# A change to a kernel

A Trainium2 kernel in Tile. Each change is traced through the code before it is run; then its result is given, and at the end why.

## The inputs

From the reference program:

~~~python
D_MODEL = 2048
BATCH = 1
SEQ = 256
DEPTH = 1
CHUNK = 64
MEM_LEN = 256
D_MIX = D_MODEL
D_POOL = D_MIX // 2
POOL_WINDOWS = (2, 4, 8, 16)
N_POOL_GROUPS = len(POOL_WINDOWS)
POOL_GROUP = D_POOL // N_POOL_GROUPS
D_GLA = D_MIX - D_POOL
GLA_HEADS = 4
GLA_DV = D_GLA // GLA_HEADS
GLA_DK = GLA_DV // 2
D_GLA_K = GLA_HEADS * GLA_DK
GLA_GATE_RANK = 16
GLA_GATE_TEMP = 16.0
XATTN_HEADS = 4
XATTN_HEAD_DIM = D_MODEL // XATTN_HEADS
D_FF = ((8 * D_MODEL // 3 + 255) // 256) * 256
RMS_EPS = 1e-6
IN_SPLITS = (D_POOL,
             D_POOL + D_GLA_K,
             D_POOL + 2 * D_GLA_K,
             D_POOL + 2 * D_GLA_K + D_GLA,
             D_POOL + 2 * D_GLA_K + 2 * D_GLA)
IN_COLS = D_POOL + 2 * D_GLA_K + 2 * D_GLA + GLA_GATE_RANK
kernel_name = "hymba_pool_gla_macaron_memxattn"
_drawn_inputs = setup_inputs
def setup_inputs(seed: int = 0) -> dict:
    key = jax.random.key(seed)
    ks = jax.random.split(key, 32)
    def dense(k, shape, fan_in):
        return jax.random.normal(k, shape, jnp.float32) * (fan_in ** -0.5)
    def gain(k, shape):
        return 1.0 + 0.02 * jax.random.normal(k, shape, jnp.float32)
    L = DEPTH
    return {
        "x": jax.random.normal(ks[0], (BATCH, SEQ, D_MODEL), jnp.float32),
        "mem": jax.random.normal(ks[1], (BATCH, MEM_LEN, D_MODEL), jnp.float32),
        "ffn1_norm": gain(ks[2], (L, D_MODEL)),
        "ffn1_w_gate": dense(ks[3], (L, D_MODEL, D_FF), D_MODEL),
        "ffn1_w_up": dense(ks[4], (L, D_MODEL, D_FF), D_MODEL),
        "ffn1_w_down": dense(ks[5], (L, D_FF, D_MODEL), D_FF),
        "mix_norm": gain(ks[6], (L, D_MODEL)),
        "w_in": dense(ks[7], (L, D_MODEL, IN_COLS), D_MODEL),
        "pool_w": dense(ks[8], (L, N_POOL_GROUPS, POOL_GROUP, POOL_GROUP), POOL_GROUP),
        "pool_scale": 1.0 + 0.1 * jax.random.normal(ks[9], (L, D_POOL), jnp.float32),
        "gla_w_a2": dense(ks[10], (L, GLA_GATE_RANK, D_GLA_K), GLA_GATE_RANK),
        "gla_b_a": 0.1 * jax.random.normal(ks[11], (L, D_GLA_K), jnp.float32),
        "gla_head_norm": gain(ks[12], (L, D_GLA)),
        "w_out": dense(ks[13], (L, D_MIX, D_MODEL), D_MIX),
        "xattn_norm": gain(ks[14], (L, D_MODEL)),
        "mem_norm": gain(ks[15], (L, D_MODEL)),
        "xattn_w_q": dense(ks[16], (L, D_MODEL, D_MODEL), D_MODEL),
        "xattn_w_kv": dense(ks[17], (L, D_MODEL, 2 * D_MODEL), D_MODEL),
        "xattn_w_o": dense(ks[18], (L, D_MODEL, D_MODEL), D_MODEL),
        "ffn2_norm": gain(ks[19], (L, D_MODEL)),
        "ffn2_w_gate": dense(ks[20], (L, D_MODEL, D_FF), D_MODEL),
        "ffn2_w_up": dense(ks[21], (L, D_MODEL, D_FF), D_MODEL),
        "ffn2_w_down": dense(ks[22], (L, D_FF, D_MODEL), D_FF),
        "final_norm": gain(ks[23], (D_MODEL,)),
    }
def setup_inputs(seed=0):
    import zlib
    import numpy as np
    out = dict(_drawn_inputs(seed))
    spreads = {}
    factors = {'ffn1_norm': 5.649,
     'mix_norm': 3.272,
     'gla_b_a': 3.692,
     'gla_head_norm': 8.0,
     'xattn_norm': 8.0,
     'mem_norm': 8.0,
     'ffn2_norm': 21.445,
     'final_norm': 8.263}
    for name, (base, spread) in spreads.items():
        noise = np.random.default_rng([zlib.crc32(name.encode()), seed]).standard_normal(out[name].shape)
        drawn = base * np.exp(spread * noise) if base else spread * noise
        out[name] = __import__('jax').numpy.asarray(drawn.astype(out[name].dtype))
    for name, factor in factors.items():
        out[name] = (out[name] * factor).astype(out[name].dtype)
    return out
~~~

## The kernel

This version passes the check below. Parts that the changes do not touch are left out, as marked.

~~~python
from contextlib import ExitStack
import concourse.bass as bass
import concourse.tile as tile
from concourse import mybir
from concourse.masks import make_identity
F32 = mybir.dt.float32
F32R = mybir.dt.float32r
AF = mybir.ActivationFunctionType
ALU = mybir.AluOpType
AX = mybir.AxisListType
PSUM = bass.MemoryType.PSUM
P = 128
D = 2048
S = 256
M = 256
FF = 5632
KT = D // P
NB = 512
CH = 64
H = 4
DK = 128
DV = 256
EPS = 1e-6
XHD = D // H
WINDOWS = (2, 4, 8, 16)
PAD = 16
G_FFN1, G_MIX, G_X, G_MEM, G_FFN2, G_PS, G_HN, G_BA, G_END = 0, 16, 32, 48, 64, 80, 88, 96, 100
class Stream:
    AHEAD = 2
    RAW = 3
    FIRST = 4
    def __init__(self):
        self.items = []
        self.units = []
        self.pending = []
    def _flush(self):
        due = [f for n, f in self.pending if n <= 0]
        self.pending = [(n, f) for n, f in self.pending if n > 0]
        self.items += [(None, f) for f in due]
    def op(self, f, after=0):
        self.pending.append((after, f))
        self._flush()
    def unit(self, load, f, split=None, prepare=None):
        self.items.append((len(self.units), f))
        self.units.append((load, split, prepare))
        self.pending = [(n - 1, h) for n, h in self.pending]
        self._flush()
    def emit(self, load, prepare, split):
        done, w, late = -1, {}, []
        for u, f in self.items:
            if u is None:
                f()
                continue
            ahead = min(u, 1) if u < self.FIRST else self.AHEAD
            while done < min(u + ahead, len(self.units) - 1):
                done += 1
                while late:
                    late.pop(0)()
                if done + 1 < len(self.units):
                    prepare(done + 1, self.units[done + 1][2])
                w[done], rest = split(done, self.units[done][1])
                def finish(done=done, rest=rest):
                    if rest:
                        rest()
                    if done + self.RAW < len(self.units):
                        load(done + self.RAW)
                if rest:
                    late.append(finish)
                else:
                    finish()
            f(*w.pop(u))
def build(ctx, tc, I, out):
    nc = tc.nc
    st = Stream()
    head = ctx.enter_context(tc.tile_pool(name="head", bufs=1))
    main = ctx.enter_context(tc.tile_pool(name="main", bufs=1))
    wpool = ctx.enter_context(tc.tile_pool(name="wpool", bufs=1))
    const = ctx.enter_context(tc.tile_pool(name="const", bufs=1))
    tmp = ctx.enter_context(tc.tile_pool(name="tmp", bufs=1))
    psum = ctx.enter_context(tc.tile_pool(name="psum", bufs=4, space=PSUM))
    scope = {"stack": None}
    def open_scope(name, shared=None):
        def f():
            scope["shared"] = shared or {}
            scope["stack"] = ExitStack()
            scope["pool"] = scope["stack"].enter_context(
                tc.tile_pool(name=name, bufs=1, reuse_waits="tile")
            )
        return f
    def close_scope():
        scope["stack"].close()
        scope["stack"] = None
    def ptile(name):
        return psum.tile([P, 2, NB], F32, tag="ps", name=name)
    def four(ps):
        return ps.rearrange("p a (b c) -> p (a b) c", c=S)
    cnt = [0]
    def uid(s):
        cnt[0] += 1
        return f"{s}{cnt[0]}"
    def ctile():
        return scope["pool"].tile([P, 2, S], F32, tag="c", name=uid("c"), bufs=2)
    def ttile():
        return scope["pool"].tile([P, 2, S], F32, tag="t", name=uid("t"), bufs=3)
    LINE = 32
    def whole_lines(pool, shape, dt, tag, name, bufs=1):
        n = 1
        for s in shape[1:]:
            n *= s
        t = pool.tile([shape[0], -(-n // LINE) * LINE], dt, tag=tag, name=name, bufs=bufs)[:, :n]
        if len(shape) == 3:
            t = t.rearrange("p (a b) -> p a b", b=shape[2])
        elif len(shape) == 4:
            t = t.rearrange("p (a b c) -> p a b c", b=shape[2], c=shape[3])
        return t
    def ctl(name, shape):
        return whole_lines(const, shape, F32, name, name)
    ident = head.tile([P, P], F32, tag="ident", name="ident")
    make_identity(nc, ident)
    ones = const.tile([P, P], F32, tag="ones", name="ones")
# ... lines 121 to 130 left out
    dram = ctx.enter_context(tc.tile_pool(name="dram", bufs=1, space=bass.MemoryType.DRAM))
    X = [dram.tile([S, 2 * NB], F32, tag=f"X{b}", name=f"X{b}") for b in range(2)]
    xs = main.tile([P, KT, 2, S], F32R, tag="xs", name="xs")
    ys = main.tile([P, KT, 2, S], F32R, tag="ys", name="ys")
    def gcol(i):
        return gains[:, i : i + 1]
    def bc(r, n=2):
        return r.unsqueeze(1).to_broadcast([P, n, r.shape[1]])
    def f32(ap):
        return ap.bitcast(F32)
    def spare_transposes(n):
        ps = ptile(uid("pwarm"))
        for _ in range(n):
            nc.tensor.transpose(ps[:, 0, :P], ident, ident)
    def rsqrt(dst, sums, n, w):
# ... lines 146 to 151 left out
        if w == 1:
            nc.vector.tensor_scalar(
                out=v, in0=v, scalar1=dst, scalar2=r, op0=ALU.mult, op1=ALU.add
            )
        else:
            nc.vector.tensor_tensor(out=v, in0=v, in1=dst, op=ALU.mult)
            nc.vector.tensor_tensor(out=v, in0=v, in1=r, op=ALU.add)
        return nc.vector.reciprocal(out=dst, in_=v)
    def diagonal(col):
        d = scope["pool"].tile([P, P], F32, tag="diag", name=uid("diag"), bufs=4)
        nc.vector.tensor_scalar_mul(d, ident, col)
        return d
    def spread(ps, t, d):
        nc.tensor.matmul(ps[:, t * P : (t + 1) * P], ones, d, start=True, stop=True)
    def split_scaled(dst, kt, src, scale):
        hi = nc.scalar.activation(dst[:, kt, 0, :], src, AF.Copy, scale=scale)
        lo = nc.vector.scalar_tensor_tensor(
            out=dst[:, kt, 1, :], in0=src, scalar=scale, in1=f32(dst[:, kt, 0, :]),
            op0=ALU.mult, op1=ALU.subtract,
        )
        return hi, lo
    latest = {}
    def in_turn(engine, f):
        if engine in latest:
            with tc.issue_after(latest[engine].ins):
                latest[engine] = f()
        else:
            latest[engine] = f()
    def behind_weights(f):
        with tc.issue_after(latest["vector"].ins), tc.issue_after(latest["scalar"].ins):
            return f()
    def among_weights(f):
        scalar, vector = behind_weights(f)
        latest["vector"] = vector
        if scalar is not None:
            latest["scalar"] = scalar
    def split_weights(hi, lo, src):
        in_turn("scalar", lambda: nc.scalar.copy(hi, src))
        in_turn("vector", lambda: nc.vector.tensor_tensor(
            out=lo, in0=src, in1=f32(hi), op=ALU.subtract
        ))
    def split(hi, lo, src):
        high = nc.scalar.copy(hi, src)
        return high, nc.vector.tensor_tensor(out=lo, in0=src, in1=f32(hi), op=ALU.subtract)
    def split_pair(dst, kt, src):
        split(dst[:, kt : kt + 2, 0, :], dst[:, kt : kt + 2, 1, :], src)
    def row_squares(src, c):
        for h in range(2):
            j = tmp.tile([P, S], mybir.dt.bfloat16, tag="q", name=uid("q"))
            nc.scalar.activation(j, src[h], AF.Square, accum_out=ss[:, h, c : c + 1])
    diag, rows = {}, {}
    def finish_norm(n, spread_too=True):
        nc.vector.tensor_reduce(out=sums, in_=ss[:, :, :n], axis=AX.X, op=ALU.add)
        done = rsqrt(Rcol, sums, D, 2)
        if spread_too:
            diag["R"] = [diagonal(Rcol[:, t : t + 1]) for t in range(2)]
        return done
    def spread_norm():
        ps = ptile(uid("ps"))
        for t in range(2):
            spread(ps[:, 0, :], t, diag["R"][t])
        R = rows["R"] = scope["pool"].tile([P, S], F32, tag="R", name=uid("R"))
        nc.vector.tensor_copy(R, ps[:, 0, :S])
    def joined(ps, dst, scale=None, first=False):
        c = ctile()
        nc.scalar.copy(c, ps[:, :, S:])
        add = nc.vector.tensor_tensor(out=dst, in0=ps[:, :, :S], in1=c, op=ALU.add)
        if first:
            latest["vector"] = add
        if scale is not None:
            nc.vector.tensor_tensor(out=dst, in0=dst, in1=bc(scale), op=ALU.mult)
    def block_a(srcs, act, evict, delays=(0, 1)):
        n_k = 4 * len(srcs)
        held = {}
        def unit(gi):
            def fn(wh, wl):
# ... lines 228 to 230 left out
                for kk in range(4):
# ... lines 232 to 234 left out
                    for n in range(4):
# ... lines 236 to 241 left out
                        for i, (o, w, x) in enumerate(parts):
                            nc.tensor.matmul(
                                o, w, x, start=k == 0 and i == 0, stop=last and i == 1
                            )
            return fn
# ... lines 247 to 250 left out
    def products(ps, act, k, h, wh, wl, first, last):
        tok = slice(h * P, (h + 1) * P)
        parts = [(act[:, k, 0, tok], wh), (act[:, k, 0, tok], wl), (act[:, k, 1, tok], wh)]
        for i, (a, w) in enumerate(parts):
            nc.tensor.matmul(ps, a, w, start=first and i == 0, stop=last and i == 2)
    def block_t(srcs, act, evict, delays=(0, 0), amid=None):
        n_k = 2 * len(srcs)
        held = {}
        def unit(gi):
            def fn(wh, wl):
                if gi == 0:
                    held["ps"] = [ptile(uid("pt")) for _ in range(2)]
                wh, wl = (w.rearrange("p (k j n) -> p k j n", j=2, n=NB) for w in (wh, wl))
                quarters = [(j, kk) for j in range(2) for kk in range(2)]
                if amid is not None and gi == 0:
                    quarters.sort(key=lambda q: q[1])
                for n, (j, kk) in enumerate(quarters):
                    if amid is not None and n == (1 if gi else 2):
                        amid(gi)
                    k = 2 * gi + kk
                    for h in range(2):
                        products(held["ps"][j][:, h, :], act, k, h, wh[:, kk, j], wl[:, kk, j],
                                 k == 0, k == n_k - 1)
            return fn
        for gi, src in enumerate(srcs):
            st.unit(src, unit(gi))
        for j in range(2):
            st.op(lambda j=j: evict(j, held["ps"][j]), delays[j])
    def jtile():
        return tmp.tile([P, NB], F32, tag="j", name=uid("j"))
    class Sums:
        def __init__(self, name, act, pairs, over):
            self.name, self.act, self.pairs, self.over = name, act, pairs, over
        def make(self, g):
            act, i = self.act, self.pairs.index(g)
            n = 3 if self.over else 4
            if i == 0:
                self.tile = scope["pool"].tile(
                    [P, len(self.pairs), 2, n, P], F32R, tag=self.name, name=uid(self.name)
                )
            a, k = jtile(), slice(2 * g, 2 * g + 2)
            nc.vector.tensor_tensor(
                out=a.rearrange("p (k s) -> p k s", k=2), in0=f32(act[:, k, 0, :]),
                in1=f32(act[:, k, 1, :]), op=ALU.add,
            )
            a = a.rearrange("p (n s) -> p n s", n=4)
            p11, p21, p12, p22 = (a[:, m] for m in range(4))
            nc.vector.tensor_tensor(out=p11, in0=p11, in1=p21, op=ALU.subtract)
            nc.vector.tensor_tensor(out=p21, in0=p22, in1=p21, op=ALU.subtract)
            nc.vector.scalar_tensor_tensor(
                out=p22, in0=p11, scalar=-1.0, in1=p22, op0=ALU.mult, op1=ALU.subtract
            )
            nc.vector.tensor_tensor(out=p12, in0=p12, in1=p22, op=ALU.add)
            done = split(self.tile[:, i, 0], self.tile[:, i, 1], a[:, 4 - n :])
            if self.over:
                done = split(act[:, 2 * g, 0, P:], act[:, 2 * g, 1, P:], p11)
            return done
        def parts(self, g):
            i, n = self.pairs.index(g), 3 if self.over else 4
            t = [[self.tile[:, i, p, m] for p in range(2)] for m in range(n)]
            return [[self.act[:, 2 * g, p, P:] for p in range(2)]] + t if self.over else t
    def seven_tile(tag, n, dt, u, bufs):
        name = f"{tag}{u}"
        tag, size, bufs = scope["shared"].get(tag, (tag, n, bufs))
        return scope["pool"].tile([P, size], dt, tag=tag, name=name, bufs=bufs)[:, :n]
    def add_weights(u, raw):
        t = seven_tile("T", 4 * NB, F32, u, 1)
        w = raw.rearrange("p (b n) -> p b n", n=NB)
        v = t.rearrange("p (b n) -> p b n", n=NB)
        for o, a, b in (
            (v[:, 0:2], w[:, 1:3], w[:, 0:1].to_broadcast([P, 2, NB])),
            (v[:, 2], v[:, 0], w[:, 2]),
            (v[:, 3], v[:, 2], w[:, 3]),
        ):
            in_turn("vector", lambda: nc.vector.tensor_tensor(out=o, in0=a, in1=b, op=ALU.add))
        return t
    def split_seven(u, raw, t):
        th, tl = (
            wpool.tile([P, 4 * NB], F32R, tag=n, name=f"{n}{u}", bufs=st.AHEAD + 1)
            for n in ("wh", "wl")
        )
        r = [seven_tile(n, 3 * NB, F32R, u, 2) for n in ("xh", "xl")]
        split_weights(*r, raw[:, NB:])
        split_weights(th, tl, t)
        parts = [x.rearrange("p (b n) -> p b n", n=NB) for x in (th, tl, *r)]
        return [parts], None
    def seven(banks, act, sums, g, fresh, ends, weights):
        th, tl, rh, rl = weights
        k0, k1, lo, hi = 2 * g, 2 * g + 1, slice(0, P), slice(P, S)
# ... lines 340 to 349 left out
        for n in order:
            (a, b), wh, wl = table[n]
            for j, (x, w) in enumerate(((a, wh), (a, wl), (b, wh))):
                nc.tensor.matmul(
                    banks[n], x, w, start=n in fresh and j == 0, stop=n in ends and j == 2
                )
    def block_s(srcs, act, sums, order, evict, merge=None, sevens=None):
        sevens = [g for g in order if g in (sevens or sums.pairs)]
        held, seen = {"banks": {}}, set()
        def banks(*names):
            t = ptile(uid("pt"))
            for i, n in enumerate(names):
                held["banks"][n] = t[:, i]
            return t
        def open_whole():
            if "ps" not in held:
                c = banks("P2", "P4")
                held["ps"] = (banks("P3", "P0"), c)
        def open_parts():
            held["parts"] = (banks("P1", "P6"), banks("P7", "P5"))
        names = {(1, 0): "P2", (1, 1): "P4", (0, 0): "P3", (0, 1): "P0"}
        def unit_s(g):
            def fn(weights):
                if g == sevens[0]:
                    open_parts()
                open_whole()
                fresh = {f"P{i}" for i in range(1, 8)} - seen
                seen.update(fresh)
                ends = ("P1", "P5", "P6", "P7") if g == sevens[-1] else ()
                seven(held["banks"], act, sums, g, fresh, ends, weights)
            return fn
        def unit_p(g):
            def fn(wh, wl):
                open_whole()
                wh, wl = (w.rearrange("p (k j n) -> p k j n", j=2, n=NB) for w in (wh, wl))
                for j in (1, 0):
                    for h in range(2):
                        n = names[j, h]
                        for kk in range(2):
                            products(held["banks"][n], act, 2 * g + kk, h, wh[:, kk, j],
                                     wl[:, kk, j], n not in seen and kk == 0,
                                     g == order[-1] and kk == 1)
                        seen.add(n)
            return fn
        def combine():
            e = held["e"] = scope["pool"].tile([P, 4, NB], F32, tag="sg", name=uid("sg"), bufs=2)
            a, b = held["parts"]
            nc.scalar.copy(e[:, 0], a[:, 0])
            nc.vector.tensor_tensor(out=e[:, 3], in0=a[:, 1], in1=e[:, 0], op=ALU.add)
            nc.vector.tensor_tensor(
                out=e[:, 1:3], in0=b, in1=e[:, 3:4].to_broadcast([P, 2, NB]), op=ALU.add
            )
            nc.vector.tensor_tensor(out=e[:, 3], in0=b[:, 1], in1=e[:, 1], op=ALU.add)
            if merge is not None:
                merge(e[:, 2:4], e[:, 0:2])
        def join(j):
            if merge is not None:
                evict(j, held["ps"][j])
                return
            e = held["e"][:, 0:2] if j else held["e"][:, 2:4]
            nc.vector.tensor_tensor(
                out=e, in0=held["ps"][j], in1=e, op=ALU.add if j else ALU.subtract
            )
            evict(j, e)
        for g in order:
            if g in sevens:
                st.unit(srcs[g], unit_s(g), split_seven, add_weights)
                if g == sevens[-1]:
                    st.op(combine)
            else:
                st.unit(srcs[g], unit_p(g))
        for j in (1, 0):
            st.op(lambda j=j: join(j))
    def block_b(srcs, act, evict, delay=0):
        n_k = 4 * len(srcs)
        held = {}
        def unit(gi):
            def fn(wh, wl):
                if gi == 0:
                    held["ps"] = ptile(uid("pb"))
                wh, wl = (w.rearrange("p (k n) -> p k n", n=NB) for w in (wh, wl))
                for kk in range(4):
                    k = 4 * gi + kk
                    for h in range(2):
                        products(held["ps"][:, h, :], act, k, h, wh[:, kk], wl[:, kk],
                                 k == 0, k == n_k - 1)
            return fn
        for gi, src in enumerate(srcs):
            st.unit(src, unit(gi))
        st.op(lambda: evict(held["ps"]), delay)
    def wload(dst, w, k0, n, n0, cols=NB):
        nc.sync.dma_start(
            dst, w[k0 * P : (k0 + n) * P, n0 : n0 + cols].rearrange("(k p) n -> p k n", p=P)
        )
    def wblock(w, n0, k0=0, nk=KT):
        def src(k):
            return lambda raw: wload(raw.rearrange("p (k n) -> p k n", n=NB), w, k, 4, n0)
        return [src(k0 + k) for k in range(0, nk, 4)]
    loaded = []
    def wwide(w, n0, k0=0, nk=KT):
        def src(k):
            def load(raw):
                raw = raw.rearrange("p (k n) -> p k n", n=2 * NB)
                if len(loaded) < 3:
                    for kk in range(2):
                        parts = (0, NB) if not loaded else (0,)
                        for c in parts:
                            n = 2 * NB // len(parts)
                            wload(raw[:, kk : kk + 1, c : c + n], w, k + kk, 1, n0 + c, n)
                else:
                    wload(raw, w, k, 2, n0, 2 * NB)
                next(first_loads, None)
                loaded.append(1)
            return load
        return [src(k0 + k) for k in range(0, nk, 2)]
    def wtwo(wa, wb, n0, k0=0, nk=KT):
        def src(k):
            def load(raw):
                raw = raw.rearrange("p (k j n) -> p k j n", j=2, n=NB)
                for j, w in enumerate((wa, wb)):
                    wload(raw[:, :, j, :], w, k, 2, n0)
            return load
        return [src(k0 + k) for k in range(0, nk, 2)]
    def gain_columns(names, queue):
        t = rows["gain"] = scope["pool"].tile([P, P], F32, tag="gain", name=uid("gain"), bufs=2)
        if len(names) > 1:
            behind_weights(lambda: nc.vector.memset(t, 0.0))
        for name, at, n in names:
            queue.dma_start(t[at : at + n, :], I[name].rearrange("o (k p) -> (o k) p", p=P))
    def turn_gains(lo, hi):
        ps = ptile(uid("pgain"))
        n = hi if lo == 0 else P
        nc.tensor.transpose(ps[:, 0, :n], rows["gain"][:n, :], ident[:n, :n])
        copied = nc.vector.tensor_copy(gains[:, lo:hi], ps[:, 0, lo:hi])
        if lo == 0:
            latest["vector"] = copied
    xrows = {}
    def x_tile(b):
        xrows[b] = scope["pool"].tile([P, 2, 2 * NB], F32, tag="sg", name=uid("x"), bufs=2)
        return xrows[b]
    def load_x(c):
        b = c // 4
        if c % 4 == 0:
            x_tile(b)
        at = (c % 4) * S
        nc.sync.dma_start(
            xrows[b][:, :, at : at + S],
            I["x"][0].rearrange("(h p) d -> p h d", p=P)[:, :, c * S : (c + 1) * S],
        )
    def first_load_order():
        for c in range(1, 8):
            load_x(c)
            yield
    first_loads = first_load_order()
    def x_cols(c, n):
        b = c // (2 * NB)
        return xrows[b][:, :, c - b * 2 * NB : c - b * 2 * NB + n]
    def x_chunk(c):
        v = ptile(uid("px"))[:, 0, :].rearrange("p (a b) -> p a b", a=2)
        k = 2 * c
        for j in range(2):
            for h in range(2):
                nc.tensor.transpose(
                    v[:, j, h * P : (h + 1) * P], x_cols((k + j) * P, P)[:, h], ident
                )
        for j in range(2):
            rows["parts", c, j] = split_scaled(xs, k + j, v[:, j, :], gcol(G_FFN1 + k + j))
        if c:
            latest["scalar"], latest["vector"] = rows["parts", c, 1]
    def amid_first(u):
        for c in ((1,), (2,), (3, 4))[u] if u < 3 else (u + 2,):
            if c < 8:
                x_chunk(c)
    def x_squares(c):
        with tc.issue_after(rows["parts", c, 1][0].ins):
            row_squares([x_cols(c * S, S)[:, h] for h in range(2)], c)
    def more_gains():
        gain_columns(
            [("mix_norm", G_MIX, 16), ("xattn_norm", G_X, 16), ("mem_norm", G_MEM, 16),
             ("ffn2_norm", G_FFN2, 16), ("pool_scale", G_PS, 8), ("gla_head_norm", G_HN, 8),
             ("gla_b_a", G_BA, 4)], nc.sync,
        )
    def fetch_x(b, src=None):
        t = x_tile(b)
        for h in range(2):
            rows_h = slice(h * P, (h + 1) * P)
            nc.sync.dma_start(
                t[:, h], X[b][rows_h, :] if src is None else src[rows_h, b * 2 * NB : (b + 1) * 2 * NB]
            )
    def store_x(b):
        for h in range(2):
            nc.sync.dma_start(X[b][h * P : (h + 1) * P, :], xrows[b][:, h])
    def residual(scale, b, last=1):
        def evict(j, ps):
            x = x_cols((2 * b + j) * NB, NB)
            nc.vector.scalar_tensor_tensor(
                out=x, in0=ps, scalar=scale, in1=x, op0=ALU.mult, op1=ALU.add
            )
            if j == last:
                store_x(b)
        return evict
    def early_parts(scale, b):
        def merge(minus, plus):
            for j, e, s in ((1, plus, scale), (0, minus, -scale)):
                x = x_cols((2 * b + j) * NB, NB)
                nc.vector.scalar_tensor_tensor(
                    out=x, in0=e, scalar=s, in1=x, op0=ALU.mult, op1=ALU.add
                )
        return merge
    def fold(c, gain):
        v = four(ptile(uid("px")))
        x = x_cols(c * NB, NB)
        for j in range(4):
            for h in range(2):
                nc.tensor.transpose(
                    v[:, j, h * P : (h + 1) * P], x[:, h, j * P : (j + 1) * P], ident
                )
        def parts():
            for j in range(4):
                done = split_scaled(xs, 4 * c + j, v[:, j, :], gcol(gain + 4 * c + j))
            return done
        among_weights(parts)
        for h in range(2):
            q = tmp.tile([P, NB], F32, tag="j", name=uid("j"))
            nc.scalar.activation(q, x[:, h], AF.Square, accum_out=ss[:, h, c : c + 1])
    Y_PAIRS, Y_ORDER, Y_SEVEN = (0, 4), ((1, 2, 3, 4, 0, 5, 6, 7), (1, 2, 0, 3, 4, 5, 6, 7)), ((0,), (0, 4))
    y_sums = Sums("ye", ys, Y_PAIRS, True)
    def make_y_sums(first=2):
        for g, after in zip(Y_PAIRS, (first, 4)):
            st.op(lambda g=g: among_weights(lambda: y_sums.make(g)), after)
    def into_x(w, act, scale, gain=None, k0=0, nk=KT, spread_too=True, src=None,
               sums=None):
        for b in range(2):
            st.op(lambda b=b: fetch_x(b, src), 2)
            cols = wwide(w, b * 2 * NB, k0, nk)
            if sums is None:
                block_t(cols, act, residual(scale, b))
            else:
                block_s(cols, act, sums, Y_ORDER[b], residual(scale, b, 0), early_parts(scale, b),
                        Y_SEVEN[b])
            if gain is not None:
                for j in range(2):
                    st.op(lambda c=2 * b + j: fold(c, gain), 1)
        if gain is not None:
            st.op(lambda: finish_norm(4, spread_too), 2)
            if spread_too:
                st.op(spread_norm, 3)
    FF_PARTS = ((0, 4), (4, 4), (8, 3))
    PAIRS = (0, 2, 4)
    CLEAR = PAIRS[-1] + 2
    def ffn(wg, wu, wd, down, amid=None):
        gate = {}
        x_sums = Sums("xe", xs, PAIRS, False)
        def hidden():
            e = scope["pool"].tile([P, 4, NB], F32, tag="sg", name=uid("sg"), bufs=2)
            return {0: e[:, 2:4], 1: e[:, 0:2]}
        def ev_gate(j, c, fresh):
            if fresh and fresh == 1 + j:
                gate["new"] = hidden()
            g = gate["new"][j] if fresh else c
            gate[j] = g
            for h in range(2):
                nc.scalar.activation(g[:, h, :], c[:, h, :], AF.Silu, scale=Rcol[:, h : h + 1])
        def late_up(held, j, c):
            behind_weights(lambda: ev_up(j, c, held))
        def ev_up(j, c, held=gate):
            g = held[j]
            for h in range(2):
                nc.vector.scalar_tensor_tensor(
                    out=g[:, h, :], in0=c[:, h, :], scalar=Rcol[:, h : h + 1], in1=g[:, h, :],
                    op0=ALU.mult, op1=ALU.mult,
                )
        def turn(g, k):
            v = four(ptile(uid("ph")))
            for i in range(4):
                for h in range(2):
                    nc.tensor.transpose(
                        v[:, i, h * P : (h + 1) * P], g[:, h, i * P : (i + 1) * P], ident
                    )
            split(ys[:, k : k + 4, 0, :], ys[:, k : k + 4, 1, :], v)
        for i, g in enumerate(PAIRS):
            st.op(lambda g=g: among_weights(lambda: x_sums.make(g)), (5, 7, 8)[i])
        for lo, n in FF_PARTS:
            whole = n == KT // 4
            for b in range(0, n - 1, 2):
                n0 = (lo + b) * NB
                if lo == b == 0:
                    block_t(wwide(wg, n0), xs, lambda j, ps: ev_gate(j, ps, 1), amid=amid)
                else:
                    block_s(wwide(wg, n0), xs, x_sums, range(8), lambda j, c: ev_gate(j, c, 0))
                held, up = {}, {}
                into_down = whole and b
                block_s(wwide(wu, n0), xs, x_sums, range(8), up.__setitem__)
                st.op(lambda held=held: held.update(gate))
                for j in (1, 0):
                    st.op(lambda j=j, held=held, up=up: late_up(held, j, up[j]),
                          0 if into_down else 3)
                wait = 1 if into_down else CLEAR
                for j in range(2):
                    st.op(lambda j=j, b=b, held=held: turn(held[j], 4 * (b + j)), wait)
            if n % 2:
                def both(j, c):
                    if j:
                        ev_gate(1, c, 0)
                        gate[0] = gate[1]
                    else:
                        ev_up(0, c)
                block_s(wtwo(wu, wg, (lo + n - 1) * NB), xs, x_sums, range(8), both)
                st.op(lambda n=n: turn(gate[0], 4 * (n - 1)), 1)
            if whole:
                make_y_sums()
            down(wd, 4 * lo, 4 * n, lo + n == FF // NB, y_sums if whole else None)
    st.op(lambda: spare_transposes(12))
    st.op(lambda: turn_gains(0, G_MIX))
    st.op(lambda: x_chunk(0))
    st.op(lambda: spare_transposes(4))
    for c in range(8):
        st.op(lambda c=c: x_squares(c), min(c + 1, 6))
    def first_factor():
        nc.scalar.activation(chain[:, 1, 0:2], invc[:, 0:2], AF.Sqrt)
        done = finish_norm(8, False)
        return nc.scalar.activation(sums, Rcol, AF.Silu), done
    st.op(lambda: among_weights(first_factor), 6)
    st.op(more_gains, 14)
    st.op(lambda: turn_gains(G_MIX, G_END), 22)
    def down_first(wd, k0, nk, last, sums):
        into_x(wd, ys, 0.5, G_MIX if last else None, k0, nk, src=None if k0 else I["x"][0],
               sums=sums)
    ffn(I["ffn1_w_gate"][0], I["ffn1_w_up"][0], I["ffn1_w_down"][0], down_first,
        amid_first)
    st.op(close_scope, 1)
    st.op(open_scope("s_mix"), 1)
    w_in = I["w_in"][0]
    mix = {}
    def mt(name, shape, tag=None, bufs=1):
        t = whole_lines(scope["pool"], shape, F32, tag or name, uid(name), bufs)
        mix[name] = t
        return t
    def mixer_constants():
        keep = mt("keep", [P, S])
        nc.gpsimd.memset(keep, 1.0)
        for c in range(S // CH):
            nc.gpsimd.memset(keep[:, c * CH : c * CH + 1], 0.0)
        wa2 = mt("wa2", [32, H * DK])
        for i in range(2):
            nc.sync.dma_start(wa2[16 * i : 16 * i + 16, :], I["gla_w_a2"][0])
    st.op(mixer_constants, 2)
    def m4():
        return scope["pool"].tile([P, 2 * 2 * (S + PAD)], F32, tag="m4", name=uid("m4"), bufs=3)
    def as_pad(t):
        return t[:, : 2 * (S + PAD)].rearrange("p (a b) -> p a b", a=2)
    def as_four(t):
        return t[:, : 4 * S].rearrange("p (a b) -> p a b", a=4)
    def ev_pool(b):
        def evict(p, ps):
# ... lines 705 to 707 left out
            L = S + PAD
# ... lines 709 to 711 left out
            while n < w:
                lo = 2 * n - 1
                nc.vector.tensor_tensor(
                    out=dst[:, :, lo:L], in0=src[:, :, lo:L], in1=src[:, :, lo - n : L - n], op=ALU.add
                )
                src, dst, other, n = dst, other, dst, 2 * n
# ... lines 718 to 727 left out
    def load_pool(raw):
        nc.sync.dma_start(
            raw.rearrange("p (g t d) -> p g t d", g=4, t=2),
            I["pool_w"][0].rearrange("g (t p) d -> p g t d", p=P),
        )
# ... lines 733 to 746 left out
    def pool_out(g):
        for dt in range(2):
            split_scaled(ys, 2 * g + dt, mix["pp", g][:, dt, :], gcol(G_PS + 2 * g + dt))
    def load_a(raw):
        nc.sync.dma_start(
            raw[:, : KT * 16].rearrange("p (k c) -> p k c", c=16),
            w_in[:, 8 * NB :].rearrange("(k p) c -> p k c", p=P),
        )
    def split_a(w, raw):
        src = raw[:, : KT * 16].rearrange("p (k c) -> p k c", c=16)
        v = w.rearrange("p (k c) -> p k c", c=P)
        nc.vector.tensor_scalar_mul(v, bc(ident, KT), 0.0)
        split(v[:, :, 0:16], v[:, :, 16:32], src)
    def a_unit(w):
        ps = mix["pa"] = ptile(uid("pa"))
        w = w.rearrange("p (k c) -> p k c", c=P)
        for k in range(KT):
            nc.tensor.matmul(
                ps[:, 0, :], w[:, k, :], xs[:, k].rearrange("p a b -> p (a b)"),
                start=k == 0, stop=k == KT - 1,
            )
    def ev_a():
        ps = mix["pa"]
        c = ctile()
        t = mt("aT", [32, S])
        nc.scalar.copy(c[:32, 0, :], ps[:32, 0, S:])
        nc.vector.tensor_tensor(out=t, in0=ps[:32, 0, :S], in1=c[:32, 0, :], op=ALU.add)
        nc.vector.tensor_tensor(out=t, in0=t, in1=rows["R"][:32, :], op=ALU.mult)
    def decay():
        v = four(ptile(uid("pz")))
        for h in range(H):
            nc.tensor.matmul(
                v[:, h, :], mix["wa2"][:, h * DK : (h + 1) * DK], mix["aT"], start=True, stop=True
            )
        z, e, cum = (as_four(m4()) for _ in range(3))
# ... lines 782 to 795 left out
        E = mt("E", [P, 4 * 4])
# ... lines 797 to 806 left out
        F = mt("F", [P, 3, 4])
# ... lines 808 to 810 left out
    def ev_q(p, ps):
        if p == 0:
            mt("q", [P, H, S])
        q = mix["q"][:, 2 * p : 2 * p + 2, :]
        joined(ps, q)
        nc.vector.scalar_tensor_tensor(
            out=q, in0=q, scalar=DK ** -0.5, in1=bc(rows["R"]), op0=ALU.mult, op1=ALU.mult
        )
    def ev_k(p, ps):
        if p == 0:
            mt("k", [P, H, S])
        k = mix["k"][:, 2 * p : 2 * p + 2, :]
        joined(ps, k)
        nc.vector.tensor_tensor(out=k, in0=k, in1=mix["e"][:, 2 * p : 2 * p + 2, :], op=ALU.mult)
    block_a(wblock(w_in, 0), xs, ev_pool(0))
    block_a(wblock(w_in, NB), xs, ev_pool(1))
    st.unit(load_a, a_unit, split_a)
    st.op(ev_a)
    st.op(decay, 2)
    block_a(wblock(w_in, 2 * NB), xs, ev_q)
    block_a(wblock(w_in, 3 * NB), xs, ev_k)
    st.unit(load_pool, pool_unit)
    for g in range(4):
        st.op(lambda g=g: pool_out(g))
    def ev_v(b):
        def evict(ps):
            if b == 0:
                mt("v", [P, 2, 2 * NB])
                s = mt("ST", [P, 2, S])
                nc.gpsimd.memset(s[64:128, 0, 0:CH], 0.0)
                nc.gpsimd.memset(s[64:128, 1, 2 * CH : 3 * CH], 0.0)
            for h in range(2):
                nc.scalar.activation(
                    mix["v"][:, h, b * NB : (b + 1) * NB], ps[:, h, :], AF.Copy, scale=Rcol[:, h : h + 1]
                )
        return evict
    def scores(h):
# ... lines 848 to 850 left out
        QD = m4()
        at = (0, 3 * CH, 5 * CH)
# ... lines 853 to 861 left out
        for j in range(4):
            part = slice((j % 2) * CH, (j % 2 + 1) * CH)
            rhs = QD[:, at[j] + j * CH : at[j] + S] if j < 3 else q[:, 3 * CH :]
            nc.tensor.matmul(
                ps[part, j // 2, j * CH : S], kd[:, j * CH : (j + 1) * CH], rhs, start=True, stop=True
            )
        s = mix["ST"]
# ... lines 869 to 871 left out
    def attend(h):
        s, v = mix["ST"], mix["v"]
        po = ptile(uid("po"))
        for vt in range(2):
            col = h * DV + vt * P
            nc.tensor.matmul(
                po[:, vt, :S], v[:, 0, col : col + P], s[:, 0, :], start=True, stop=False
            )
            nc.tensor.matmul(
                po[:, vt, 2 * CH : S], v[:, 1, col : col + P], s[:, 1, 2 * CH :], start=False, stop=True
            )
        if h % 2 == 0:
# ... lines 884 to 888 left out
    def head_squares(h):
        sq = mix["osq", h]
        nc.vector.tensor_tensor(out=sq[:, 0, :], in0=sq[:, 0, :], in1=sq[:, 1, :], op=ALU.add)
    def head_norms(b):
        pn = ptile(uid("pn"))
        for i in range(2):
            sq = mix["osq", 2 * b + i]
            for t in range(2):
                nc.tensor.matmul(
                    pn[:, 0, 2 * i + t : 2 * i + t + 1], sq[:, 0, t * P : (t + 1) * P],
                    ones[:, 0:1], start=True, stop=True,
                )
        r = mt("r", [P, 4])
        rsqrt(r, pn[:, 0, :4], DV, 4)
        mix["diag"] = [diagonal(r[:, i : i + 1]) for i in range(4)]
    def head_scale(b):
        ps = ptile(uid("ps"))
        for i in range(4):
            spread(ps[:, i // 2, :], i % 2, mix["diag"][i])
        for i in range(2):
            oz = mix["oz", b][:, 2 * i : 2 * i + 2, :]
            nc.vector.tensor_tensor(out=oz, in0=oz, in1=bc(ps[:, i, :S]), op=ALU.mult)
    def ev_g(b):
        def evict(p, ps):
            h = 2 * b + p
            t = ttile()
            joined(ps, t, rows["R"], b == 0)
            nc.scalar.activation(t, t, AF.Silu)
            for vt in range(2):
                nc.vector.scalar_tensor_tensor(
                    out=t[:, vt, :], in0=mix["oz", b][:, 2 * p + vt, :], scalar=gcol(G_HN + 2 * h + vt),
                    in1=t[:, vt, :], op0=ALU.mult, op1=ALU.mult,
                )
            split_pair(ys, 8 + 2 * h, t)
# ... lines 923 to 931 left out
        st.op(lambda b=b: head_norms(b), 5 - 2 * b)
        st.op(lambda b=b: head_scale(b), 6 - b)
# ... lines 934 to 938 left out
    def xt(name, shape, dt=F32, tag=None, bufs=1):
        t = whole_lines(scope["pool"], shape, dt, tag or name, uid(name), bufs)
        xa[name] = t
        return t
    def mem_in():
        for h in range(2):
            t = xt(f"mem{h}", [P, D], tag="kv", bufs=2)
            nc.sync.dma_start(t, I["mem"][0, h * P : (h + 1) * P, :])
    def mem_squares(lo, hi):
        for c in range(lo, hi):
            row_squares([xa[f"mem{h}"][:, c * S : (c + 1) * S] for h in range(2)], c)
    def mem_norm():
        nc.vector.tensor_reduce(out=sums, in_=ss, axis=AX.X, op=ALU.add)
        rsqrt(Rm, sums, D, 2)
        for h in range(2):
            nc.vector.tensor_scalar_mul(xa[f"mem{h}"], xa[f"mem{h}"], Rm[:, h : h + 1])
    def mem_fold(c):
        v = four(ptile(uid("tm")))
        for j in range(4):
            for h in range(2):
                nc.tensor.transpose(
                    v[:, j, h * P : (h + 1) * P],
                    xa[f"mem{h}"][:, c * NB + j * P : c * NB + (j + 1) * P], ident,
                )
        for j in range(4):
            split_scaled(xs, 4 * c + j, v[:, j, :], gcol(G_MEM + 4 * c + j))
# ... lines 965 to 968 left out
        st.op(lambda c=c: behind_weights(lambda: mem_squares(2 * c, 2 * c + 2)), c + 3)
    st.op(lambda: behind_weights(mem_norm), 7)
    w_q, w_kv, w_o = I["xattn_w_q"][0], I["xattn_w_kv"][0], I["xattn_w_o"][0]
    def ev_Q(h):
        def evict(p, ps):
            t = ttile()
            joined(ps, t, rows["R"])
            split_pair(ys, 4 * h + 2 * p, t)
        return evict
    def ev_K(p, ps):
        if p == 0:
            xt("K", [P, 4, 2, M], F32R, tag="kv", bufs=2)
        t = ttile()
        joined(ps, t)
        split_pair(xa["K"], 2 * p, t)
    def ev_V(ps):
        V = xt("V", [P, 2, 2, XHD], F32R, tag="kv", bufs=2)
        split(V[:, :, 0, :], V[:, :, 1, :], ps)
# ... lines 987 to 1009 left out
    def probs(h):
        ps = ptile(uid("pt"))
        for mtile in range(2):
            for t in range(2):
                nc.tensor.transpose(
                    ps[:, mtile, t * P : (t + 1) * P], xa["P"][:, t, mtile * P : (mtile + 1) * P], ident
                )
        PT = xt("PT", [P, 2, 2, S], F32R)
        split(PT[:, :, 0, :], PT[:, :, 1, :], ps[:, :, :S])
    def values(h):
        for p in range(2):
            ps = ptile(uid("pv"))
            for d in range(2):
                col = slice((2 * p + d) * P, (2 * p + d + 1) * P)
                parts = [(m, a, b) for m in range(2) for a, b in ((0, 0), (0, 1), (1, 0))]
                for i, (m, a, b) in enumerate(parts):
                    nc.tensor.matmul(
                        ps[:, d, :S], xa["V"][:, m, a, col], xa["PT"][:, m, b, :],
                        start=i == 0, stop=i == 5,
                    )
            split_pair(ys, 4 * h + 2 * p, ps[:, :, :S])
# ... lines 1031 to 1037 left out
        st.op(lambda h=h: logits(h), 2)
        st.op(lambda h=h: probs(h), 3)
        block_b(wblock(w_kv, D + h * NB), xs, ev_V)
        st.op(lambda h=h: values(h), 1)
# ... lines 1042 to 1046 left out
    def last_gain():
        fin["gB"] = scope["pool"].tile([P, D], F32, tag="T", name="gB")
        nc.sync.dma_start(fin["gB"], I["final_norm"].partition_broadcast(P))
    def down_last(wd, k0, nk, last, sums):
        if last:
            down_end(wd, k0, nk)
        else:
            into_x(wd, ys, 0.5, None, k0, nk, sums=sums)
    def down_end(wd, k0, nk):
# ... lines 1056 to 1069 left out
        def unit(b, k):
            def fn(wh, wl):
                for h in range(2):
                    mm(b, k, h, wh, wl)
            return fn
        def end_unit(b):
            def fn(wh, wl):
                kept.append((wh, wl))
                mm(b, nk - 2, 0, wh, wl)
            return fn
        def update(nb, h):
            if h == 0:
                t = scope["pool"].tile([P, 3 * NB], F32, tag=("xh", "xl")[nb % 2], name=uid("O"), bufs=2)
                fin[nb] = t[:, : 2 * NB].rearrange("p (h n) -> p h n", h=2)
            xn = x_cols(nb * NB, NB)[:, h]
            return nc.vector.scalar_tensor_tensor(
                out=xn, in0=acc_ps[nb][:, h, :], scalar=0.5, in1=xn, op0=ALU.mult, op1=ALU.add
            )
        def square(nb, h):
            return nc.scalar.activation(
                fin[nb][:, h], x_cols(nb * NB, NB)[:, h], AF.Square, accum_out=ss[:, h, nb : nb + 1]
            )
        def weigh(nb, h):
            nc.gpsimd.tensor_tensor(
                out=fin[nb][:, h], in0=x_cols(nb * NB, NB)[:, h],
                in1=fin["gB"][:, nb * NB : (nb + 1) * NB], op=ALU.mult,
            )
        def in_order(ins):
            return tc.keep_in_program_order(ins)
        def row_factor(h, between=None):
# ... lines 1100 to 1112 left out
            in_order(nc.vector.reciprocal(out=r, in_=v))
        def finish(engine, h, c, lo=0, hi=NB, queue=nc.sync):
            at = slice(c * NB + lo, c * NB + hi)
            x, r = fin[c][:, h, lo:hi], Rcol[:, h : h + 1]
            o = x_cols(c * NB, NB)[:, h, lo:hi]
            if engine is nc.scalar:
                in_order(nc.scalar.activation(o, x, AF.Copy, scale=r))
            elif h == 1 and c >= 2:
                in_order(nc.vector.scalar_tensor_tensor(
                    out=o, in0=o, scalar=r, in1=fin["gB"][:, at], op0=ALU.mult, op1=ALU.mult
                ))
            else:
                in_order(nc.vector.tensor_scalar_mul(o, x, r))
            queue.dma_start(out[0, h * P : (h + 1) * P, at], o)
# ... lines 1127 to 1151 left out
        def ready_sqrt():
            tc.keep_in_program_order(nc.scalar.activation(sums, Rcol, AF.Sqrt))
# ... lines 1154 to 1165 left out
    raws, summed = {}, {}
    def prepare(u, f):
        if f:
            summed[u] = f(u, raws[u])
    def load(u):
        raws[u] = wpool.tile([P, 4 * NB], F32, tag="raw", name=f"raw{u}", bufs=st.RAW)
        st.units[u][0](raws[u])
    def split_unit(u, own):
        raw = raws.pop(u)
        if own is split_seven:
            return split_seven(u, raw, summed.pop(u))
        parts = [
            wpool.tile([P, 4 * NB], F32R, tag=t, name=f"{t}{u}", bufs=st.AHEAD + 1)
# ... lines 1179 to 1183 left out
        hi, lo = parts
# ... lines 1185 to 1197 left out
_INS = ['x', 'mem', 'ffn1_norm', 'ffn1_w_gate', 'ffn1_w_up', 'ffn1_w_down', 'mix_norm', 'w_in',
# ... lines 1199 to 1201 left out
_OUT = (1, S, D)
def program(shapes):
    import concourse.bacc as _bacc
    nc = _bacc.Bacc("TRN2", target_bir_lowering=False, num_devices=1)
    args = {
        name: nc.dram_tensor(f"in_{name}", shapes[name], F32, kind="ExternalInput").ap()
        for name in _INS
    }
    out = nc.dram_tensor("out", _OUT, F32, kind="ExternalOutput").ap()
    with tile.TileContext(nc, schedule_with_timeline_sim=True) as tc, ExitStack() as ctx:
        build(ctx, tc, args, out)
    return nc
def kernel(**inputs):
    import numpy as _np
    from concourse.bass_utils import run_bass_kernel_spmd as _run
    arrays = {f"in_{name}": _np.ascontiguousarray(inputs[name]) for name in _INS}
    nc = program({name: arrays[f"in_{name}"].shape for name in _INS})
    r = _run(nc, [arrays], core_ids=[0])
    return r.results[0]["out"]
~~~

## The check

Each version is built for the chip and then run in the instruction-level simulator with its race detector on. The run must end, and the outputs must be finite and agree with the reference within bounds. A version can fail by a data race, a semaphore race, a deadlock, NaN or inf, wrong values, a read of memory that it has not written, or a refusal by the build. The simulator fills memory that was never written with NaN and refuses most reads of bytes that still belong to an earlier tile. Tile gives a tile its slot at its first write; tiles of one tag take their slots in the order in which the code first writes them, while other ready work may be reordered; a deadlock over slots is found when the kernel is built.

## Change 1, to the kernel above

~~~diff
--- before.py
+++ after.py
@@ -595,11 +595,11 @@
             if spread_too:
                 st.op(spread_norm, 3)
     FF_PARTS = ((0, 4), (4, 4), (8, 3))
-    PAIRS = (0, 2, 4)
-    CLEAR = PAIRS[-1] + 2
+    PAIRS, ORDER = (0, 2, 4, 6), (0, 1, 2, 3, 4, 6, 5, 7)
+    CLEAR = 7
     def ffn(wg, wu, wd, down, amid=None):
         gate = {}
-        x_sums = Sums("xe", xs, PAIRS, False)
+        x_sums = Sums("xe", xs, PAIRS, True)
         def hidden():
             e = scope["pool"].tile([P, 4, NB], F32, tag="sg", name=uid("sg"), bufs=2)
             return {0: e[:, 2:4], 1: e[:, 0:2]}
@@ -628,7 +628,7 @@
                     )
             split(ys[:, k : k + 4, 0, :], ys[:, k : k + 4, 1, :], v)
         for i, g in enumerate(PAIRS):
-            st.op(lambda g=g: among_weights(lambda: x_sums.make(g)), (5, 7, 8)[i])
+            st.op(lambda g=g: among_weights(lambda: x_sums.make(g)), (5, 7, 9, 10)[i])
         for lo, n in FF_PARTS:
             whole = n == KT // 4
             for b in range(0, n - 1, 2):
@@ -636,10 +636,10 @@
                 if lo == b == 0:
                     block_t(wwide(wg, n0), xs, lambda j, ps: ev_gate(j, ps, 1), amid=amid)
                 else:
-                    block_s(wwide(wg, n0), xs, x_sums, range(8), lambda j, c: ev_gate(j, c, 0))
+                    block_s(wwide(wg, n0), xs, x_sums, ORDER, lambda j, c: ev_gate(j, c, 0))
                 held, up = {}, {}
                 into_down = whole and b
-                block_s(wwide(wu, n0), xs, x_sums, range(8), up.__setitem__)
+                block_s(wwide(wu, n0), xs, x_sums, ORDER, up.__setitem__)
                 st.op(lambda held=held: held.update(gate))
                 for j in (1, 0):
                     st.op(lambda j=j, held=held, up=up: late_up(held, j, up[j]),
@@ -654,7 +654,7 @@
                         gate[0] = gate[1]
                     else:
                         ev_up(0, c)
-                block_s(wtwo(wu, wg, (lo + n - 1) * NB), xs, x_sums, range(8), both)
+                block_s(wtwo(wu, wg, (lo + n - 1) * NB), xs, x_sums, ORDER, both)
                 st.op(lambda n=n: turn(gate[0], 4 * (n - 1)), 1)
             if whole:
                 make_y_sums()
~~~

### Trace

1. Diff, in order.
- `PAIRS, ORDER = (0, 2, 4, 6), (0, 1, 2, 3, 4, 6, 5, 7)` and `CLEAR = 7`: a fourth seven-product pair, a new unit order, and a later delay for `turn`.
- `Sums("xe", xs, PAIRS, True)`: tag `xe` changes shape, and `make` now overwrites `xs[:, 2g, :, P:]`.
- Delays `(5, 7, 9, 10)` replace `(5, 7, 8)`: places of four `make` calls among the units.
- `ORDER` replaces `range(8)` in the gate, up and `both` blocks. This touches PSUM tag `ps`, tags `sg`, `T`, `xh`, `xl`, `wh`, `wl`, and the start and stop flags.

2. Does `xe` grow? Before it was 3·2·4·128·4 = 12288 bytes per partition. With `n = 3` it is 4·2·3·128·4 = 12288 bytes. There is no change. `self.tile[:, i, 0]` is [P, 3, P] and `a[:, 4 - n :]` is `a[:, 1:]`, also three blocks. `parts` puts the overwritten `xs` block first and the three others after it, which gives four entries in the old sequence. The body of `seven` is partly left out; it takes the same form from `y_sums`, which already has `over` true.

3. Is raw `xs[:, 2g, :, P:]` still wanted after `make(g)` overwrites it? The only plain use of an even pair is the first `block_t`, units 0 to 7. `pending` counts unit calls, so `make(0)` stands after unit 4, `make(2)` after unit 6, `make(4)` after unit 8 and `make(6)` after unit 9. `block_t` reads pair g in unit g, so each overwrite comes behind its read. The first users are unit 8 (g=0), unit 10 (g=2), unit 12 (g=4) and unit 13 (g=6), all later than their `make`. Pairs 1, 3, 5 and 7 are never overwritten. In the first feed-forward `amid_first` writes chunk 6 at unit 4 and chunk 7 at unit 5, ahead of `make(6)`. `fold` with the last gain rewrites whole rows of `xs` afterwards. The overwrite is sound in order.

4. Accumulation flags. `sevens` becomes [0, 2, 4, 6]. At g=0 `fresh` holds P1 to P7, and afterwards `seen` blocks another start. P0 starts in the plain unit g=1 with `kk == 0`. P1, P5, P6 and P7 end at g=6; P0, P2, P3 and P4 end at g=7, `kk == 1`, since `order[-1]` is 7. The flags close.

5. PSUM slots. There are four `ps` tiles of two banks each, and a seven block holds all four until `combine`. In the new order `combine` follows position 5 (g=6). `turn` with delay 7 comes after position 6 (g=5), once the two parts tiles have been read. That closes for `CLEAR`.

6. What other `ps` request has a fixed unit count? `st.op(lambda: turn_gains(G_MIX, G_END), 22)` falls due after unit 21. Units 16 to 23 are the next gate block, so unit 21 is position 5, g=6. `unit` flushes pending work before `st.op(combine)` is reached, so the transpose asks for a fifth tile ahead of `combine`. Must `combine` wait for it? It reads `a` and `b`, writes `sg`, and reads neither `gains` nor the transposed tile. Its scalar and vector work is ready once g=6's matmuls finish and may be reordered ahead, which frees the parts tiles. This is a wait, and no cycle follows from it.

7. `sg` slots, two of them. At the gate block after `e0` (hidden) and `e1` (up), `late_up` at delay 3 finishes with `e1`, so the `combine` at position 5 can take that slot. `turn` at delay 7 frees `e0` before the next block's `combine`. The same holds in the `both` block.

8. Now the weight preparation. The new order places 4 and 6 side by side; in `range(8)` with pairs 0, 2, 4 a plain unit stood between any two sevens. Can two sevens be adjacent? In `emit`, the iteration for `done` runs
`prepare(done + 1, self.units[done + 1][2])`
and only then
`w[done], rest = split(done, self.units[done][1])`.
For sevens, `prepare` is `add_weights` and `split` is `split_seven`.

9. First trips by hand. Unit 8 (g=0) is prepared in iteration `done=7` and writes T8. Iteration `done=8` prepares unit 9, which is plain, so `if f:` does nothing; then `split_seven(8)` reads T8. Unit 10 (g=2) is prepared in iteration 9, after T8's readers. These are well ordered.

10. Middle trip. Iteration `done=11` prepares unit 12 (g=4): `add_weights(12)` writes T12. Iteration `done=12` first prepares unit 13 (g=6), so `add_weights(13)` asks for T13. The tile comes from `seven_tile("T", 4 * NB, F32, u, 1)`, one slot. T12's readers are in `split_weights(th, tl, t)` of `split_seven(12)`, emitted after this `prepare`. T13's first write therefore waits for those reads.

11. Can those reads be scheduled ahead of the additions for 13? `add_weights` sends each sum through `in_turn("vector", ...)`, so `latest["vector"]` becomes its last addition of unit 13. `split_seven(12)` then calls `split_weights(*r, raw[:, NB:])` and `split_weights(th, tl, t)`, both through `in_turn("vector", ...)`. Under `tc.issue_after(latest[engine].ins)` the vector subtraction that reads T12 must be issued after unit 13's last addition. That addition reads `v[:, 2]` of T13, which depends on T13's first write, which needs T12's slot. T12 is released only after that subtraction. The cycle is closed on one engine with one slot: first write of T13, release of T12, `tl` subtraction of unit 12, additions of unit 13. Reordering other ready work cannot break it, because the edge is explicit.

12. Might `T` have a second slot? `scope["shared"].get(tag, (tag, n, bufs))` can remap it, and the opening calls of the two feed-forward scopes are left out. In the last scope `last_gain` takes tag `T` at [P, D] = 4·NB and `update` takes `xh`/`xl` at 3·NB, which match the default names and sizes, so one slot is what the printed lines show. The same adjacency occurs in every block of both `ffn` calls. The other orders agree with this constraint: `Y_ORDER[1]` = (1, 2, 0, 3, 4, ...) keeps 3 between its sevens 0 and 4, and `Y_ORDER[0]` has only the seven 0. Across blocks the last unit is plain 7, so no further adjacency arises.

13. Weighing. The overwrite of `xs`, the space, the flags and the `sg` slots all hold up, and the early `turn_gains` request is at most a stall. The single-slot `T` cycle between units 12 and 13 does not depend on timing. It comes at slot allocation, before any simulation. The forecast is a deadlock found when the kernel is built.

Verdict before the run: it deadlocks (chance of passing: 4 in 100).

### Result

The version deadlocked.

~~~text
DeadlockException: Deadlock detected!
Tile raw15_672 (needed by I-673, InstDMACopy from kernel.py::441) is waiting for a slot of tag 'raw' of pool 'wpool' (bufs=3); all of that tag's slots are held by raw12_540, raw13_579, raw14_624.
Tile T13_660 (needed by I-661, InstTensorTensor from kernel.py::325) is waiting for a slot of tag 'T' of pool 's_ffn1' (bufs=1); all of that tag's slots are held by T12_616.
If the tiles on a line above must be live at the same time, raise bufs= for their tag or give some of them another tag.
  line 1218, in kernel: nc = program({name: arrays[f"in_{name}"].shape for name in _INS})
  line 1211, in program: with tile.TileContext(nc, schedule_with_timeline_sim=True) as tc, ExitStack() as ctx:
~~~

## Trying a fix

Steps 10 and 11 found this: `T13_660` (I-661, `add_weights` of unit 13) waits for the one `T` slot held by `T12_616`; `raw15_672`, blocked by `raw12_540` to `raw14_624`, only follows. After a seven, `emit` must split before preparing; `ORDER` may stay.

~~~diff
--- before.py
+++ after.py
@@ -57,7 +57,10 @@
                 while late:
                     late.pop(0)()
-                if done + 1 < len(self.units):
+                own, more = self.units[done], done + 1 < len(self.units)
+                if more and not own[2]:
                     prepare(done + 1, self.units[done + 1][2])
-                w[done], rest = split(done, self.units[done][1])
+                w[done], rest = split(done, own[1])
+                if more and own[2]:
+                    prepare(done + 1, self.units[done + 1][2])
                 def finish(done=done, rest=rest):
                     if rest:
~~~

T12's readers now precede the additions of unit 13, so the vector edge and the slot wait point the same way. Space is unchanged, and units before a plain neighbour keep their order. With 2 slots, `xl` for unit 13 reuses unit 10's, whose products are already emitted. The remaining risks are `turn_gains` asking for a fifth PSUM tile before `combine`, and the left-out placement of `last_gain` on `T`. Neither shows a cycle, so a pass is likelier. Chance of passing: 80 in 100.

The patched version passed the check.

The pass confirms the cause and the single hunk; the patched version was not run on a chip. It cures the fault: the one `T` slot already demanded that order, so no overlap or part of the change is lost. "`emit` must split before preparing" is too strong, since a second `T` slot would also break the cycle, space permitting. `last_gain`'s placement was left out and stays unseen. No other printed place needs the same mend.

## Why change 1 failed

The rule comes from the code and the message: a tile cannot take the only slot of its tag while a needed reader of the old tile is ordered behind the new tile's writer.

In the passing kernel `PAIRS = (0, 2, 4)` with `range(8)` put a plain unit between any two sevens. The plain unit has no preparation, so each seven was split before the next one's sums were asked for.

On a chip. The build stops while the instructions are being ordered, so no program exists and nothing reaches a chip.

The trace in hindsight. The forecast was right, and steps 10 and 11 decided it.

Step 12 is false where it says "in every block of both `ffn` calls". The opening gate block is a `block_t` without sevens, and the down blocks do not use `ORDER`; the adjacency is in the `block_s` calls that take `ORDER`.

Step 12 also rested on left-out scope calls for the slot count. The message settles that for `s_ffn1`. Step 2 rested partly on the left-out body of `seven`. The trace did not name the stalled raw load, a consequence of the same cycle. The patched version keeps the new pairs, order and delays, and its pass supports the trace's closing of the `xs` overwrite, the flags and the early `turn_gains` request.

To carry over. When a change reorders units in a software pipeline, look for newly adjacent units that share a one-slot tag, and check whether the next unit's writer is emitted before the current unit's readers and ordered ahead of them, by an explicit issue-order edge as here or by any other dependency.
